# A change to a kernel

A Trainium2 kernel in raw Bass. Each change is traced through the code before it is run; then its result is given, and at the end why.

## The inputs

From the reference program:

~~~python
D_MODEL = 1024
BATCH = 1
SEQ = 256
DEPTH = 1
DEC_BATCH = 8
DEC_SEQ = 4
PAST_LEN = 2048
PAGE_SIZE = 128
CHUNK = 128
A_GROUPS = 8
A_WIDTH = D_MODEL
A_GROUP_DIM = A_WIDTH // A_GROUPS
CONV_CH = D_MODEL
CONV_WIDTH = 31
N_EXPERTS = 32
TOP_K = 4
D_EXPERT = D_MODEL
SWIGLU_LIMIT = 7.0
SWIGLU_ALPHA = 1.702
EXPERT_BLOCK = 128
EPS = 1e-5
PROJ_COLS = 2 * A_WIDTH + 2 * CONV_CH + 2 * D_MODEL
kernel_name = "gated_chunk_gmlp_conformer_moe_step"
_drawn_inputs = setup_inputs
def setup_inputs(seed: int = 0) -> dict:
    key = jax.random.key(seed)
    ks = iter(jax.random.split(key, 40))
    def nrm(shape, scale):
        return jax.random.normal(next(ks), shape, jnp.float32) * scale
    L, D, E, F = DEPTH, D_MODEL, N_EXPERTS, D_EXPERT
    return {
        "x_prompt": nrm((BATCH, SEQ, D), 1.0),
        "x_sample": nrm((DEC_BATCH, DEC_SEQ, D), 1.0),
        "cache_conv": nrm((L, DEC_BATCH, CONV_WIDTH - 1, CONV_CH), 0.5),
        "norm_mix_g": 1.0 + nrm((L, D), 0.02),
        "w_in": nrm((L, D, PROJ_COLS), D ** -0.5),
        "ln_v_g": 1.0 + nrm((L, A_WIDTH), 0.02),
        "ln_v_b": nrm((L, A_WIDTH), 0.02),
        "w_spatial": nrm((L, A_GROUPS, CHUNK, CHUNK), CHUNK ** -0.5),
        "b_spatial": 1.0 + nrm((L, A_GROUPS, CHUNK), 0.02),
        "w_branch_a": nrm((L, A_WIDTH, D), A_WIDTH ** -0.5),
        "conv_w": nrm((L, CONV_WIDTH, CONV_CH), CONV_WIDTH ** -0.5),
        "conv_b": nrm((L, CONV_CH), 0.02),
        "ln_conv_g": 1.0 + nrm((L, CONV_CH), 0.02),
        "ln_conv_b": nrm((L, CONV_CH), 0.02),
        "w_branch_b": nrm((L, CONV_CH, D), CONV_CH ** -0.5),
        "b_branch_b": nrm((L, D), 0.02),
        "b_gate_a": nrm((L, D), 0.02),
        "b_gate_b": nrm((L, D), 0.02),
        "w_out": nrm((L, D, D), D ** -0.5),
        "norm_ffn_g": 1.0 + nrm((L, D), 0.02),
        "w_router": nrm((L, D, E), D ** -0.5),
        "b_router": nrm((L, E), 0.01),
        "w_up": nrm((L, E, D, 2 * F), D ** -0.5),
        "b_up": nrm((L, E, 2 * F), 0.02),
        "w_down": nrm((L, E, F, D), F ** -0.5),
        "b_down": nrm((L, E, D), 0.02),
        "norm_final_g": 1.0 + nrm((D,), 0.02),
    }
def setup_inputs(seed=0):
    import zlib
    import numpy as np
    out = dict(_drawn_inputs(seed))
    spreads = {}
    factors = {'b_gate_a': 3.257, 'b_up': 5.465, 'b_down': 6.231, 'norm_final_g': 2.784}
    for name, (base, spread) in spreads.items():
        noise = np.random.default_rng([zlib.crc32(name.encode()), seed]).standard_normal(out[name].shape)
        drawn = base * np.exp(spread * noise) if base else spread * noise
        out[name] = __import__('jax').numpy.asarray(drawn.astype(out[name].dtype))
    for name, factor in factors.items():
        out[name] = (out[name] * factor).astype(out[name].dtype)
    return out
~~~

## The kernel

This version passes the check below. Parts that the changes do not touch are left out, as marked.

~~~python
import concourse.bass as bass
from concourse import mybir
from contextlib import ExitStack
F32 = mybir.dt.float32
I32 = mybir.dt.int32
ALU = mybir.AluOpType
ACT = mybir.ActivationFunctionType
AX = mybir.AxisListType
P = 128
D = 1024
KC = D // P
SEQ = 256
DB, DS = 8, 4
NS = DB * DS
T = SEQ + NS
NT = 3
ROWS = [P, P, NS]
W = 31
HIST = W - 1
SEG = HIST + DS
CB = HIST + SEQ + DB * SEG
G = 8
NE = 32
TOPK = 4
BLK = NE
QN = P // BLK
MAX_ROUNDS = -(-T // BLK)
MAX_ITEMS = NE + (T * TOPK) // BLK
COLUMN_MAX = MAX_ROUNDS * NE * NE - 1
FIXED = 2
SPREAD = 19
ROUND_BITS = 15 * NE
SLOTS = 12
SLOT = 2048
UP_SLOTS = 8
DOWN_SLOTS = SLOTS - UP_SLOTS
PARKED = 6
MIX_BLOCKS = 36
FILLS = MIX_BLOCKS // SLOTS
EPS = 1e-5
LIMIT = 7.0
ALPHA = 1.702
ABSENT = 4096.0
SENTINEL = 3.0e38
def token_slices(tt):
    return slice(tt * P, tt * P + ROWS[tt])
# ... lines 47 to 50 left out
        src = w_in[0, :, start:start + 256]
# ... lines 52 to 54 left out
        src = w_in[0, :, start:start + 256]
    elif n < 32:
        w = [w_b, w_a][(n - 24) // 4]
        src = w[0, :, (n % 4) * 256:(n % 4) * 256 + 256]
# ... lines 59 to 61 left out
def hybrid_layer(nc, a, out):
    with ExitStack() as ctx:
        def sb(name, shape, dt=F32):
            return ctx.enter_context(nc.sbuf_tensor(name, shape, dt))
        def sem(name):
            return ctx.enter_context(nc.semaphore(name))
        ring = sb("ring", [P, SLOTS, SLOT])
        xt = sb("xt", [P, 2, D])
        xq = sb("xq", [P, 256])
        stage = sb("stage", [P, NT, D])
# ... lines 72 to 74 left out
        ones = sb("ones", [P, P])
        below = sb("below", [P, P])
        slot_ids = sb("slot_ids", [P, MAX_ROUNDS * BLK + BLK])
# ... lines 78 to 84 left out
        WT = sb("WT", [P, G, P])
        WS = sb("WS", [NS, G, NS])
        bmask = sb("bmask", [NS, DB])
        same_row = sb("same_row", [P, QN, NS])
        below_q = sb("below_q", [NS, QN, NS])
        rep4 = sb("rep4", [DS, DB, DS])
        tmpc = sb("tmpc", [P, 2, T])
# ... lines 92 to 106 left out
        big = sb("big", [P, KC * CB])
        R1 = sb("R1", [P, KC * T])
        R2 = sb("R2", [P, KC * T])
        R3 = sb("R3", [P, KC * T])
        R4 = sb("R4", [P, KC * T])
        def view(t, c):
            return t[:, :].rearrange("p (c t) -> p c t", c=c)
# ... lines 114 to 132 left out
        def carve(region, n, rows=P):
            lo = pos[region]
            pos[region] = lo + n
            assert pos[region] <= regs[region].shape[1]
            return regs[region][0:rows, lo:lo + n]
# ... lines 138 to 149 left out
        mask = carve("prod", NT * NE).rearrange("p (t e) -> p t e", t=NT)
        gates = carve("prod", NT * NE).rearrange("p (t e) -> p t e", t=NT)
        rankm = carve("prod", NT * NE).rearrange("p (t e) -> p t e", t=NT)
        need = carve("prod", MAX_ROUNDS - 1, NE)
        key_row, less = (carve("prod", NE, NE) for _ in range(2))
        placed = carve("prod", 2 * NE, NE)
        key_col, rank, place, blocks = (carve("prod", 1, NE) for _ in range(4))
        ends, started, begins = (carve("prod", NE) for _ in range(3))
        item_place, item_expert, item_begin, item_column = (carve("prod", 1) for _ in range(4))
        parked = (big[:, 0:SLOT], big[:, SLOT:2 * SLOT], R1[:, 0:SLOT], R2[:, 0:SLOT], R4[:, 0:SLOT], R3[:, 0:SLOT])
        fing = spb[:].rearrange("p g i -> p (g i)")
        fingq = R3[:, SLOT:SLOT + 256]
        stageq = stage[:, 2, 0:256]
        banks = ctx.enter_context(nc.psum_tensor("banks", [P, 8, 512], F32))
        bank = [banks[:, i, :] for i in range(8)]
        UP, TB, XB, DN = bank[0:4]
        low, high = banks[:, 0:4, :], banks[:, 4:8, :]
        row_out = (high[:, :, 0:256], high[:, :, 256:512])
        tail_out = (high[:, :, 0:256], low[:, :, 0:256])
# ... lines 169 to 171 left out
        parked_full = [sem(f"parked_full{k}") for k in range(PARKED)]
# ... lines 173 to 177 left out
        stored, v_stored, st_stored = sem("stored"), sem("v_stored"), sem("st_stored")
# ... lines 179 to 202 left out
        row_mask, wr_scaled, counted = sem("row_mask"), sem("wr_scaled"), sem("counted")
# ... lines 204 to 209 left out
        logits_ready, shifted, exped, routed, first_selected = (
            sem(n) for n in ("logits_ready", "shifted", "exped", "routed", "first_selected"))
        rank_ready, gT_ready, items_known = sem("rank_ready"), sem("gT_ready"), sem("items_known")
# ... lines 213 to 223 left out
        dve_step, act_step = sem("dve_step"), sem("act_step")
        NORM_MIX, GATE_A, GATE_B, B_B, CONV_B, LNC_G, LNC_B, NORM_FFN = range(8)
        vec_names = ["norm_mix_g", "b_gate_a", "b_gate_b", "b_branch_b", "conv_b", "ln_conv_g",
                     "ln_conv_b", "norm_ffn_g"]
        def col(v, c):
            return cols[:, v, c:c + 1]
        def make_link(eng, s):
            n = [0]
            def link(ins, base=None):
                n[0] += 1
                ins.then_inc(s, 1)
                eng.wait_ge(s, n[0] if base is None else base + n[0])
            link.count = n
            return link
        def mix_block_used(n):
            if n < 8:
                return c_proj, 2 * n + 2
            if n < 24:
                return proj, 2 * (n - 8) + 2
            if n < 32:
                return (yb_ready, ya_ready)[(n - 24) // 4], 2 * (n % 4) + 2
            return mo_ready, 5
        dev_inv = prod[:].rearrange("p b t k -> p (b t k)")[:, 0:T]
        def root(dst, src, scale, done=rooted):
            nc.scalar.activation(dst, src, ACT.Sqrt, bias=eps_col[0:src.shape[0], :], scale=scale
                                 ).then_inc(done, 1)
        def load_root_table():
            nc.scalar.activation(ss[:, 15:16], eps_col[:], ACT.Sqrt, bias=eps_col[:], scale=1.0)
        def copy_v(act, c):
            b = bank[4 + c % 2]
            act.wait_ge(v_transposed, c + 1)
            nc.scalar.copy(stage[:, 0:2, c * P:(c + 1) * P], b[:, 0:2 * P].rearrange("p (t d) -> p t d", t=2)
                           ).then_inc(v_rows, 1)
            nc.scalar.copy(stage[0:NS, 2, c * P:(c + 1) * P], b[0:NS, 2 * P:3 * P]).then_inc(v_rows, 1)
        def add_output(dve, rows, tt):
            dst = xt[:, tt, :].rearrange("p (q n) -> p q n", q=QN)
            nc.vector.tensor_tensor(dst, dst, rows, ALU.add).then_inc(y_added, 1)
        def add_quarters(dve, rows):
            nc.vector.tensor_tensor(xq[:], xq[:], rows, ALU.add).then_inc(y_added, 1)
        def turn_v(pe, tr, c):
            if c == 0:
                pe.wait_ge(gate_sig, KC)
                pe.wait_ge(glu_ready, KC)
            pe.wait_ge(act_evac, c + 1)
            if c >= 2:
                pe.wait_ge(v_rows, 2 * (c - 1))
            for tt in range(NT):
                ins = tr(bank[4 + c % 2][0:ROWS[tt], tt * P:(tt + 1) * P], tmpc[:, c % 2, token_slices(tt)])
            ins.then_inc(v_transposed, 1)
        block = ctx.enter_context(nc.Block())
        @block.sync
        def _(sp):
            def load(dst, src, done):
                sp.dma_start(dst, src).then_inc(done, 16)
            def load_block(n):
                if n >= SLOTS:
                    sp.wait_ge(*mix_block_used(n - SLOTS))
                load(ring[:, n % SLOTS, :].rearrange("p (k n) -> p k n", k=KC if n < 32 else 2),
                     mix_block_source(n, a["w_in"], a["w_branch_a"], a["w_branch_b"], a["w_out"]),
                     slot_full[n % SLOTS])
            for tt in range(2):
                load(xt[:, tt, :], a["x_prompt"][0, tt * P:(tt + 1) * P, :], x_in[tt])
            load(xs_rows, a["x_sample"].rearrange("b t d -> (b t) d"), x_in[2])
            for v, name in enumerate(vec_names[4:8]):
                load(vecrows[(4 + v) * KC:(5 + v) * KC, :], a[name][0].rearrange("(c p) -> c p", p=P), vec_in)
            for n in range(4):
                load_block(n)
            cache = a["cache_conv"][0].rearrange("b h c -> (b h) c")
            for h in range(2):
                load(cache_rows[:, h, :], cache[h * 4 * HIST:(h + 1) * 4 * HIST, :], cache_in)
            load(cw_rows, a["conv_w"][0], cw_in)
            load(bup_rows, a["b_up"][0], bup_in)
            load(wsp, a["w_spatial"][0].rearrange("g i j -> i g j"), wsp_in)
            for n in range(4, 8):
                load_block(n)
            load(lnv_g, a["ln_v_g"].to_broadcast([P, D]), lnv_in)
            load(lnv_b, a["ln_v_b"].to_broadcast([P, D]), lnv_in)
            load(wr[:], a["w_router"][0].rearrange("(k p) e -> p k e", p=P), wr_in)
            load(br[:], a["b_router"].to_broadcast([P, NE]), wr_in)
            for n in range(8, SLOTS):
                load_block(n)
            for q in range(QN):
                load(xq[q * NS:(q + 1) * NS, :], a["x_sample"].rearrange("b t d -> (b t) d")[:, q * 256:(q + 1) * 256],
# ... lines 307 to 312 left out
            def load_slot(e, k):
                if k < UP_SLOTS:
                    src = a["w_up"][0, bass.ds(e, 1), k * P:(k + 1) * P, :].rearrange("e p n -> (e p) n")
                    dst = ring[:, k, :]
                else:
                    j = k - UP_SLOTS
                    src = a["w_down"][0, bass.ds(e, 1), j * 256:(j + 1) * 256, :].rearrange(
                        "e (p h) n -> p (e h n)", p=P)
                    dst = ring[:, k, :]
                sp.dma_start(dst, src).then_inc(slot_full[k], 16)
            def load_parked(e, k):
                src = a["w_up"][0, bass.ds(e, 1), k * P:(k + 1) * P, :].rearrange("e p n -> (e p) n")
                sp.dma_start(parked[k], src).then_inc(parked_full[k], 16)
            def release_parked(before):
                for k in range(PARKED):
                    sp.wait_ge(up_used, before * UP_SLOTS + (k + 1))
                    sp.sem_inc(released, 1)
            def load_up_rest(e, before):
                for k in range(PARKED, UP_SLOTS):
                    sp.wait_ge(up_used, before * UP_SLOTS + (k + 1))
                    load_slot(e, k)
            def load_down(e, before):
                for j in range(DOWN_SLOTS):
                    sp.wait_ge(down_used, before * DOWN_SLOTS + (j + 1))
                    load_slot(e, UP_SLOTS + j)
            def load_parked_again(place, after, ks):
                for k in ks:
                    sp.wait_ge(slot_full[k], place * 16 + 16 * FILLS)
                    load_parked(after, k)
            for k in range(UP_SLOTS):
                sp.wait_ge(*mix_block_used(MIX_BLOCKS - SLOTS + k))
                load_slot(0, k)
            sp.wait_ge(ya_evac, 2 * KC)
            for k in range(PARKED - 1):
                load_parked(1, k)
            for k in range(UP_SLOTS, SLOTS):
                sp.wait_ge(*mix_block_used(MIX_BLOCKS - SLOTS + k))
                load_slot(0, k)
            load_parked(1, PARKED - 1)
            sp.wait_ge(before_known, 1)
            with sp.Fori(1, NE - 1) as place:
                before = sp.value_load(items_before[0:1, bass.ds(place - 1, 1)], min_val=0, max_val=MAX_ITEMS)
                here = sp.value_load(order[0:1, bass.ds(place, 1)], min_val=0, max_val=NE - 1)
# ... lines 356 to 375 left out
            sp.wait_ge(old_rows_stored, 16)
            sp.wait_ge(v_stored, 16)
            sp.wait_ge(st_stored, 16 * (1 + DB))
        @block.gpsimd
        def _(pool):
            nc.gpsimd.memset(cprompt[:, :, 0:HIST], 0.0).then_inc(history_zero, 1)
            nc.gpsimd.memset(ident[:], 0.0).then_inc(const_step, 1)
            nc.gpsimd.memset(ones[:], 1.0).then_inc(const_step, 1)
            nc.gpsimd.memset(below[:], 1.0).then_inc(const_step, 1)
            nc.gpsimd.memset(mean_w[:], 1.0 / D).then_inc(const_step, 1)
            nc.gpsimd.memset(bmask[:], 1.0).then_inc(const_step, 1)
            nc.gpsimd.memset(eps_col[:], EPS).then_inc(const_ready, 1)
            nc.gpsimd.iota(slot_ids[:], [[1, MAX_ROUNDS * BLK + BLK]], base=0, channel_multiplier=0,
                           allow_small_or_imprecise_dtypes=True).then_inc(const_step, 1)
            nc.gpsimd.iota(item_ids[:], [[0, 1]], base=0, channel_multiplier=1,
                           allow_small_or_imprecise_dtypes=True).then_inc(const_step, 1)
            nc.gpsimd.iota(key_bias[:], [[1, NE]], base=0, channel_multiplier=0,
                           allow_small_or_imprecise_dtypes=True).then_inc(order_step, 1)
            nc.gpsimd.memset(movable[:], 1.0).then_inc(order_step, 1)
            nc.gpsimd.memset(first_place[:], float(FIXED)).then_inc(order_step, 1)
            pool.wait_ge(const_step, 7)
            nc.gpsimd.affine_select(out=ident[:], in_=ident[:], compare_op=ALU.not_equal, fill=1.0, base=0,
                                    pattern=[[-1, P]], channel_multiplier=1).then_inc(const_ready, 1)
            nc.gpsimd.affine_select(out=below[:], in_=below[:], compare_op=ALU.is_gt, fill=0.0, base=0,
                                    pattern=[[1, P]], channel_multiplier=-1).then_inc(const_ready, 1)
            nc.gpsimd.affine_select(out=bmask[:], in_=bmask[:], compare_op=ALU.is_ge, fill=0.0, base=0,
                                    pattern=[[-DS, DB]], channel_multiplier=1).then_inc(const_step, 1)
            pool.wait_ge(const_step, 8)
            nc.gpsimd.affine_select(out=bmask[:], in_=bmask[:], compare_op=ALU.is_ge, fill=0.0, base=DS - 1,
                                    pattern=[[DS, DB]], channel_multiplier=-1).then_inc(const_ready, 1)
            pool.wait_ge(order_step, 3)
            nc.gpsimd.memset(key_bias[:, 0:FIXED], SENTINEL).then_inc(order_const, 1)
            nc.gpsimd.memset(movable[0:FIXED, :], 0.0).then_inc(order_const, 1)
            nc.gpsimd.tensor_copy(first_place[0:FIXED, :], item_ids[0:FIXED, :]).then_inc(order_const, 1)
            for r in range(NE - FIXED):
                p = (SPREAD * r + NE - FIXED - 1) % (NE - FIXED)
                ins = nc.gpsimd.memset(rank_at[:, p:p + 1], float(r))
            ins.then_inc(order_const, 1)
            pool.wait_ge(glu_ready, KC)
            nc.gpsimd.tensor_copy(glu_tail[:].rearrange("p c (b t) -> p c b t", b=DB),
                                  csample[:, :, :, HIST:SEG]).then_inc(tail_packed, 1)
            for_rows = a["cache_conv"][0, :, DS:HIST, :]
            pool.dma_start(out["conv_state_sample"][0, :, 0:HIST - DS, :], for_rows
                           ).then_inc(old_rows_stored, 16)
            pool.wait_ge(small_copied, 3)
            nc.gpsimd.affine_select(out=WT[:], in_=WT[:], compare_op=ALU.is_ge, fill=0.0, base=0,
                                    pattern=[[0, G], [1, P]], channel_multiplier=-1).then_inc(wt_masked, 1)
            pool.wait_ge(wr_in, 32)
            pool.wait_ge(evac_early, 1)
            nc.gpsimd.tensor_tensor(wr[:], wr[:], cols[:, NORM_FFN, :].unsqueeze(2).to_broadcast([P, KC, NE]), ALU.mult
                                    ).then_inc(wr_scaled, 1)
            for c in range(KC):
                if c >= 1:
                    pool.wait_ge(prod_used, c)
                for t in range(DS):
                    nc.gpsimd.tensor_tensor(prod[:, :, t, :], csample[:, c, :, t:t + W],
                                            convw[:, c:c + 1, :].to_broadcast([P, DB, W]), ALU.mult
                                            ).then_inc(prod_ready, 1)
            for e in range(1, NE):
                for k in range(PARKED):
                    pool.wait_ge(parked_full[k], 16 * e)
                    pool.wait_ge(released, (e - 1) * PARKED + k + 1)
                    for h in range(4):
                        ins = nc.gpsimd.tensor_copy(ring[:, k, h * 512:(h + 1) * 512], parked[k][:, h * 512:(h + 1) * 512])
                    ins.then_inc(slot_full[k], 16)
        @block.scalar
        def _(act):
            for v, name in enumerate(vec_names[0:4]):
                act.dma_start(vecrows[v * KC:(v + 1) * KC, :], a[name][0].rearrange("(c p) -> c p", p=P)
                              ).then_inc(vec_in, 16)
            act.wait_ge(pads_zero, 1)
            nc.scalar.activation(ss[:, 15:16], ss[:, 14:15], ACT.Sqrt)
            act.wait_ge(const_ready, 4)
# ... lines 449 to 465 left out
            for n in range(4 * KC):
# ... lines 467 to 469 left out
                if kind == 0:
                    if c < 2:
                        act.wait_ge(glu_ready, KC - 1 + c)
                    else:
                        act.wait_ge(v_transposed, c - 1)
                    nc.scalar.activation(tmpc[:, c % 2, :], src, ACT.Gelu).then_inc(act_evac, 1)
                    if c >= 1:
                        copy_v(act, c - 1)
                elif kind == 1:
                    if c == 0:
                        copy_v(act, KC - 1)
                    if c == 0:
                        act.wait_ge(small_copied, 3)
                    nc.scalar.activation(uT[:, c, :], src, ACT.Gelu).then_inc(act_evac, 1)
                    if c == 0:
                        for h in range(2):
# ... lines 486 to 491 left out
                                           ).then_inc(st_ready, 1)
                        act.wait_ge(st_ready, 4)
                        act.dma_start(out["conv_state_prompt"][0, 0], st_rows[0:HIST, 0, :]).then_inc(st_stored, 16)
                        for b in range(DB):
                            act.dma_start(out["conv_state_sample"][0, b, HIST - DS:HIST, :],
                                          st_rows[b * DS:(b + 1) * DS, 1, :]).then_inc(st_stored, 16)
                elif kind == 2:
                    if c == 0:
                        act.wait_ge(st_stored, 16 * (1 + DB))
                    if c == 2:
                        act.wait_ge(v_stats, 1)
                        root(ss[:, 8:10], mv[:, 0:2, 1], 1.0)
                        root(ss[0:NS, 10:11], mv[0:NS, 2, 1:2], 1.0)
                    nc.scalar.activation(gaT[:, c, :], src, ACT.Sigmoid, bias=col(GATE_A, c)).then_inc(act_evac, 1)
                else:
                    if c == 0:
                        act.wait_ge(v_normed, NT)
                        act.wait_ge(centered, 1)
                        nc.scalar.activation(sq, conv, ACT.Square).then_inc(sq_ready, 1)
                    if c == 4:
                        act.wait_ge(var_ready, 1)
                        root(dev_inv, bank[5][:, 0:T], 1.0)
                    nc.scalar.activation(gbT[:, c, :], src, ACT.Sigmoid, bias=col(GATE_B, c)).then_inc(act_evac, 1)
            act.wait_ge(v_normed, NT)
            act.dma_start(out["chunk_v_sample"].rearrange("l b t d -> (l b t) d"), stage[0:NS, 2, :]
                          ).then_inc(v_stored, 16)
            act.wait_ge(conv_normed, 1)
            for c in range(KC):
# ... lines 520 to 522 left out
            def take_turned(tt, h):
                act.wait_ge(x2_transposed, 2 * tt + h + 1)
                nc.scalar.copy(hT[:, 4 * h:4 * h + 4, token_slices(tt)], bank[1 + h][:, :].rearrange("p (k t) -> p k t", k=4)
                               ).then_inc(h2T_ready, 1)
            def square_rows(tt):
                act.wait_ge(x2_ready, 2 * tt + 2)
                nc.scalar.activation(stage[:, tt, :], xt[:, tt, :], ACT.Square, accum_out=ss[:, tt:tt + 1]
                                     ).then_inc(squared2, 1)
                act.wait_ge(squared2, tt + 1)
                root(ss[:, 4 + tt:5 + tt], ss[:, tt:tt + 1], 1.0 / D, rooted2)
# ... lines 533 to 541 left out
            take_turned(1, 1)
            act.wait_ge(v_stored, 16)
            act.wait_ge(x2_ready, 5)
            nc.scalar.activation(stageq, xq[:], ACT.Square, accum_out=ss[:, 2:3]).then_inc(quarters_squared, 1)
# ... lines 546 to 557 left out
            def take_rows(i):
                act.wait_ge(gathered, i + 1)
                nc.scalar.copy(xg, XB[:, 0:256]).then_inc(rows_ready, 1)
            def take_raw(i):
                act.wait_ge(up_used, i * UP_SLOTS + UP_SLOTS)
                nc.scalar.copy(raw, UP[:, :]).then_inc(raw_ready, 1)
            def finish(i):
                act.wait_ge(g1_ready, i + 1)
                nc.scalar.activation(sg.rearrange("p (c t) -> p c t", c=4), lin.rearrange("p (c t) -> p c t", c=4)[:, :, 0:64],
                                     ACT.Sigmoid, scale=ALPHA).then_inc(sig_ready, 1)
                act.wait_ge(combT_turned, i + 1)
                nc.scalar.copy(combT, TB[:, 0:T]).then_inc(combT_ready, 1)
                act.wait_ge(down_used, i * DOWN_SLOTS + DOWN_SLOTS)
                nc.scalar.copy(out_sb, DN[:, 0:256]).then_inc(out_ready, 1)
# ... lines 572 to 595 left out
        def _(dve):
            link = make_link(dve, dve_step)
            V = nc.vector
# ... lines 599 to 636 left out
            def select(column):
                rank0 = column // NE & ROUND_BITS
                expert = column // NE & (NE - 1)
                for tt in range(NT):
                    ins = V.tensor_scalar(sel[:, tt, :], slot_ids[:, bass.ds(rank0, BLK)],
                                          rankm[:, tt, bass.ds(expert, 1)], None, ALU.is_equal)
                ins.then_inc(sel_ready, 1)
            def select_weighted(column):
                rank0 = column // NE & ROUND_BITS
                expert = column // NE & (NE - 1)
                for tt in range(NT):
                    ins = V.tensor_scalar(comb[:, tt], slot_ids[:, bass.ds(rank0, BLK)].unsqueeze(1).to_broadcast([P, QN, BLK]),
                                          rankm[:, tt, bass.ds(expert, 1)], gates[:, tt, bass.ds(expert, 1)],
                                          ALU.is_equal, ALU.mult)
                ins.then_inc(comb_ready, 1)
            def take_x(i):
                dve.wait_ge(rows_turned, i + 1)
                V.tensor_tensor(xT, XB[:, 256:512].rearrange("p (k t) -> p k t", k=KC),
                                cols[:, NORM_FFN, :].unsqueeze(2).to_broadcast([P, KC, BLK]), ALU.mult
                                ).then_inc(xT_ready, 1)
            def gate(c):
                dve.wait_ge(gate_sig, c + 1)
                val = bank[4 * (c // 2 % 2) + c % 2]
                V.tensor_tensor(cprompt[:, c, HIST:HIST + SEQ], val[:, 0:SEQ], tmpc[:, c % 2, 0:SEQ], ALU.mult)
                V.tensor_tensor(csample[:, c, :, HIST:SEG], val[:, SEQ:T].rearrange("p (b t) -> p b t", b=DB),
                                tmpc[:, c % 2, SEQ:T].rearrange("p (b t) -> p b t", b=DB), ALU.mult
                                ).then_inc(glu_ready, 1)
# ... lines 664 to 676 left out
            def convolve_sample(c):
                dve.wait_ge(prod_ready, DS * (c + 1))
                tail = conv[:, c, SEQ:T]
                V.tensor_reduce(tail, prod[:].rearrange("p b t k -> p (b t) k"), AX.X, ALU.add
                                ).then_inc(prod_used, 1)
                dve.wait_ge(prod_used, c + 1)
                V.tensor_scalar(tail, tail, col(CONV_B, c), None, ALU.add).then_inc(conv_done, 1)
# ... lines 684 to 761 left out
            def add_mixed(tt, h):
                dve.wait_ge(mo_ready, 2 * tt + h + 1)
                dst = xt[:, tt, h * 512:(h + 1) * 512]
                V.tensor_tensor(dst, dst, bank[4 + 2 * tt + h][:, :], ALU.add).then_inc(x2_ready, 1)
            def keep_rows(tt):
                dve.wait_ge(rooted2, tt + 1)
                col2 = ss[:, 4 + tt:5 + tt]
                V.reciprocal(col2, col2).then_inc(inverted2, 1)
                dve.wait_ge(inverted2, tt + 1)
                if tt < 2:
                    V.tensor_scalar(stage[:, tt, :], xt[:, tt, :], col2, None, ALU.mult).then_inc(rows_kept, 1)
            def route(tt):
                r = ROWS[tt]
                dve.wait_ge(logits_ready, tt + 1)
                link(V.scalar_tensor_tensor(lx[0:r, tt, 0:NE], bank[(4, 6, 5)[tt]][0:r, 0:NE], ss[0:r, 4 + tt:5 + tt],
                                            br[0:r], ALU.mult, ALU.add))
                link(V.max(top8[0:r, tt, :], lx[0:r, tt, 0:NE]))
                link(V.tensor_copy(want8[0:r, tt, 0:TOPK], top8[0:r, tt, 0:TOPK]))
                link(V.match_replace(lr[0:r, tt, :], want8[0:r, tt, :], lx[0:r, tt, :], -SENTINEL))
                link(V.tensor_tensor(mask[0:r, tt, :], lr[0:r, tt, 0:NE], lx[0:r, tt, 0:NE], ALU.not_equal))
                V.tensor_scalar(rankm[0:r, tt, :], mask[0:r, tt, :], ABSENT, -ABSENT, ALU.mult, ALU.add
                                ).then_inc(routed, 1)
            def select_first(tt):
                V.tensor_scalar(sel[:, tt, :], slot_ids[:, 0:BLK], rankm[:, tt, 0:1], None, ALU.is_equal
                                ).then_inc(first_selected, 1)
# ... lines 787 to 799 left out
            route(1)
            keep_rows(2)
            route(2)
            dve.wait_ge(rank_ready, 1)
            link(V.tensor_tensor(rankm[:, 0:2, :], rankm[:, 0:2, :], bank[7][:, 0:2 * NE].rearrange("p (t e) -> p t e", t=2),
                                 ALU.add))
            select_first(0)
            select_first(1)
            dve.wait_ge(rank_ready, 2)
            link(V.tensor_copy(rankm[:, 2, :], bank[5][:, NE:2 * NE]))
            select_first(2)
            V.tensor_tensor(gates[:], lx[:, :, 0:NE], top8[:, :, 0:1].to_broadcast([P, NT, NE]), ALU.subtract
                            ).then_inc(shifted, 1)
            dve.wait_ge(counted, 1)
            dve.wait_ge(order_const, 4)
            counts, count = DN[0:NE, 0:NE], DN[0:NE, NE:NE + 1]
            V.scalar_tensor_tensor(key_row, counts, float(NE), key_bias[:], ALU.mult, ALU.add)
            link(V.scalar_tensor_tensor(key_col, count, float(NE), item_ids[0:NE, :], ALU.mult, ALU.add))
            V.tensor_scalar(need, slot_ids[0:NE, BLK:MAX_ROUNDS * BLK:BLK], count, None, ALU.is_lt)
            link(V.tensor_scalar(less, key_row, key_col, None, ALU.is_lt))
            V.tensor_reduce(blocks, need, AX.X, ALU.add)
            link(V.tensor_reduce(rank, less, AX.X, ALU.add))
            link(V.scalar_tensor_tensor(less[:, 0:NE - FIXED], rank_at[:], rank, slot_ids[0:NE, 0:NE - FIXED],
                                        ALU.is_equal, ALU.mult))
            link(V.tensor_reduce(place, less[:, 0:NE - FIXED], AX.X, ALU.add))
# ... lines 825 to 832 left out
            V.tensor_scalar(n_bodies[:], ends[0:1, NE - 1:NE], 1.0, None, ALU.subtract)
            V.tensor_scalar(items_before[:], ends[0:1, :], 1.0, None, ALU.subtract).then_inc(before_known, 1)
            take_x(0)
            link(V.tensor_scalar(started, ends, item_ids[:, 0:1], None, ALU.is_le))
# ... lines 837 to 852 left out
            dve.wait_ge(list_turned, 1)
            V.tensor_copy(items[:], DN[0:1, 0:P]).then_inc(items_known, 1)
            dve.wait_ge(gates_kept, 1)
            for tt in range(NT):
# ... lines 857 to 866 left out
            def activate(i, column):
                dve.wait_ge(raw_turned, i + 1)
                bias = bupT[:, bass.ds(column // NE & (NE - 1), 1), :].rearrange("p e f -> p (e f)")
                V.tensor_tensor(lin.rearrange("p (f t) -> p f t", f=16), TB[:, :].rearrange("p (f t) -> p f t", f=16),
                                bias.unsqueeze(2).to_broadcast([P, 16, BLK]), ALU.add).then_inc(biased, 1)
                dve.wait_ge(biased, i + 1)
                V.tensor_scalar(lin3[:, :, 0:64], lin3[:, :, 0:64], LIMIT, None, ALU.min).then_inc(g1_ready, 1)
            def swish(i):
                V.tensor_scalar(lin3[:, :, 64:P], lin3[:, :, 64:P], LIMIT, -LIMIT, ALU.min, ALU.max).then_inc(u1_ready, 1)
                dve.wait_ge(g1_ready, i + 1)
                dve.wait_ge(sig_ready, i + 1)
                V.tensor_tensor(gs3, lin3[:, :, 0:64], sg3, ALU.mult).then_inc(gs_ready, 1)
                dve.wait_ge(u1_ready, i + 1)
                dve.wait_ge(gs_ready, i + 1)
                V.scalar_tensor_tensor(actT.rearrange("p c q t -> p c (q t)"), lin3[:, :, 64:P], 1.0, gs3, ALU.add, ALU.mult
                                       ).then_inc(act_ready, 1)
            def add_before(i, tt):
                dve.wait_ge(combined, i * NT + (tt + 1))
                add_output(dve, row_out[tt], tt) if tt < 2 else add_quarters(dve, DN[:, 256:512])
# ... lines 886 to 903 left out
            def scale_rows(tt):
                dve.wait_ge(rooted2, NT + 1 + tt)
                V.reciprocal(ss[:, 4 + tt:5 + tt], ss[:, 4 + tt:5 + tt]).then_inc(inverted3, 1)
                dve.wait_ge(inverted3, 1 + tt)
                dst, g = (xq[:], fingq) if tt == 2 else (xt[:, tt, :], fing)
                V.scalar_tensor_tensor(dst, dst, ss[:, 4 + tt:5 + tt], g, ALU.mult, ALU.mult).then_inc(y_ready, 1)
            dve.wait_ge(fing_in, 16 * (1 + QN))
            for tt in range(NT):
# ... lines 912 to 917 left out
        def _(pe):
            mm = nc.tensor.matmul
            def tr(dst, src):
                n = src.shape[0]
                return nc.tensor.transpose(dst, src, ident[0:n, 0:n])
# ... lines 923 to 930 left out
                pe.wait_ge(xs_ready, tt + 1)
                for c in range(KC):
                    if tt == 1 and c == KC - 1:
                        pe.wait_ge(evac_early, 1)
                    ins = tr(bank[c][:, tt * P:tt * P + r], stage[0:r, tt, c * P:(c + 1) * P])
                    if tt == 2:
                        ins.then_inc(x_transposed, 1)
            def keep_busy(n):
                for _ in range(n):
                    mm(TB[:, 0:NE], ones[:], below[:, 0:NE], start=True, stop=True)
            def sum_quarters(dst):
                mm(dst, same_row[:].rearrange("p q t -> p (q t)"), ss[:, 2:3], start=True, stop=True
                   ).then_inc(quarters_summed, 1)
            def gather():
                for tt in range(2):
                    gather_prompt(tt)
                gather_sample()
            def gather_prompt(tt):
                for q in range(QN):
                    mm(XB[q * BLK:(q + 1) * BLK, 0:256], sel[:, tt, :], stage[:, tt, q * 256:(q + 1) * 256],
                       start=tt == 0, stop=False)
            def gather_sample():
                for q in range(QN):
                    row = slice(q * NS, (q + 1) * NS)
                    ins = mm(XB[row, 0:256], sel[row, 2, :], stageq[row, :], start=False, stop=True)
                ins.then_inc(gathered, 1)
            def turn_rows(i):
                pe.wait_ge(rows_ready, i + 1)
                turned = XB[:, 256:512].rearrange("p (q h t) -> p h q t", q=QN, h=2)
                for h in range(2):
                    ins = tr(turned[:, h], xg[:, h * P:(h + 1) * P])
                ins.then_inc(rows_turned, 1)
            def combine(tt, rows):
                for q in range(QN):
                    ins = mm(rows[:, q, :],
                             combT[q * BLK:(q + 1) * BLK, tt * P:(tt + 1) * P],
                             out_sb[q * BLK:(q + 1) * BLK, :], start=True, stop=True)
                ins.then_inc(combined, 1)
            def combine_sample(dst):
                for q in range(QN):
                    row = slice(q * BLK, (q + 1) * BLK)
                    ins = mm(dst[row, :], combT[row, SEQ:T], out_sb[row, :], start=True, stop=True)
                ins.then_inc(combined, 1)
            def project(n, h, dst, src):
                w = ring[:, n % SLOTS, :].rearrange("p (k n) -> p k n", k=KC)
                if h == 0:
                    pe.wait_ge(slot_full[n % SLOTS], 16 * (n // SLOTS + 1))
                for k in range(KC):
                    if n == 0 and h == 0:
                        pe.wait_ge((hT_even, hT_odd)[k % 2], k // 2 + 1)
                    ins = mm(dst[:, 0:T], w[:, k, h * P:(h + 1) * P], src[:, k, :], start=k == 0, stop=k == KC - 1)
                return ins
# ... lines 983 to 1075 left out
            def wout(k):
                return ring[:, SLOTS - KC // 2 + k // 2, (k % 2) * D:(k % 2 + 1) * D]
            def mix_rows(tt, h):
                for k in range(KC):
                    if tt == 0 and h == 0:
                        pe.wait_ge(ya_evac, 2 * k + 2)
                        if k % 2 == 0:
                            pe.wait_ge(slot_full[SLOTS - KC // 2 + k // 2], 16 * FILLS)
                    ins = mm(bank[4 + 2 * tt + h][:, :], gaT[:, k, token_slices(tt)], wout(k)[:, h * 512:(h + 1) * 512],
                             start=k == 0, stop=k == KC - 1)
                ins.then_inc(mo_ready, 1)
            def mix_sample(ks):
                for k in ks:
                    for q in range(QN):
                        ins = mm(bank[0][q * NS:(q + 1) * NS, 0:256], gaT[:, k, SEQ:T], wout(k)[:, q * 256:(q + 1) * 256],
                                 start=k == 0, stop=k == KC - 1)
                return ins
            def turn_x2(tt, h):
                pe.wait_ge(x2_ready, 2 * tt + h + 1)
                if tt == 1:
                    pe.wait_ge(h2T_ready, h + 1)
                for k in range(4):
                    ins = tr(bank[1 + h][:, k * P:(k + 1) * P], xt[:, tt, h * 512 + k * P:h * 512 + (k + 1) * P])
                ins.then_inc(x2_transposed, 1)
            def logits(tt):
                for k in range(KC):
                    ins = mm(bank[(4, 6)[tt]][:, 0:NE], hT[:, k, token_slices(tt)], wr[:, k, :],
                             start=k == 0, stop=k == KC - 1)
                ins.then_inc(logits_ready, 1)
# ... lines 1105 to 1116 left out
            mix_sample(range(5, KC)).then_inc(mo_ready, 1)
            pe.wait_ge(h2T_ready, 4)
            logits(1)
            pe.wait_ge(x2_ready, 5)
            for h in range(2):
                ins = tr(bank[3][:, h * P:(h + 1) * P], xq[:, h * P:(h + 1) * P])
            ins.then_inc(x2_transposed, 1)
            pe.wait_ge(quarters_squared, 1)
            sum_quarters(bank[0][:, 256:257])
            keep_busy(3)
            pe.wait_ge(h2T_ready, 5)
            for k in range(KC):
                ins = mm(bank[5][0:NS, 0:NE], hT[:, k, SEQ:T], wr[:, k, :],
                         start=k == 0, stop=k == KC - 1)
            ins.then_inc(logits_ready, 1)
            keep_busy(3)
            pe.wait_ge(routed, 2)
            mm(bank[7][:, 0:NE], below[:], mask[:, 0, :], start=True, stop=True)
            mm(bank[7][:, NE:2 * NE], ones[:], mask[:, 0, :], start=True, stop=False)
            mm(bank[7][:, NE:2 * NE], below[:], mask[:, 1, :], start=False, stop=True).then_inc(rank_ready, 1)
            keep_busy(2)
            pe.wait_ge(routed, 3)
            for t2 in range(2):
                mm(bank[5][:, NE:2 * NE], ones[:], mask[:, t2, :], start=t2 == 0, stop=False)
            mm(bank[5][:, NE:2 * NE], below_q[:].rearrange("p q t -> p (q t)"), mask[0:NS, 2, :], start=False, stop=False)
            mm(bank[5][:, NE:2 * NE], same_row[0:NS].rearrange("p q t -> p (q t)"), rankm[0:NS, 2, :],
               start=False, stop=True).then_inc(rank_ready, 1)
            for t2 in range(2):
                mm(DN[:, 0:NE], ones[:], mask[:, t2, :], start=t2 == 0, stop=False)
            mm(DN[:, 0:NE], ones[0:NS, :], mask[0:NS, 2, :], start=False, stop=True)
            for t2 in range(2):
                mm(DN[0:NE, NE:NE + 1], mask[:, t2, :], ones[:, 0:1], start=t2 == 0, stop=False)
            mm(DN[0:NE, NE:NE + 1], mask[0:NS, 2, :], ones[0:NS, 0:1], start=False, stop=True).then_inc(counted, 1)
            for tt in range(2):
                pe.wait_ge(first_selected, tt + 1)
                pe.wait_ge(rows_kept, tt + 1)
                gather_prompt(tt)
            pe.wait_ge(first_selected, 3)
            pe.wait_ge(rows_kept, 3)
            gather_sample()
            pe.wait_ge(expert_placed, 1)
            mm(bank[6][:, 0:2 * NE], ones[0:NE, :], placed, start=True, stop=True).then_inc(order_summed, 1)
            keep_busy(3)
            turn_rows(0)
            keep_busy(3)
            def up(k, fills):
                pe.wait_ge(slot_full[k], fills)
                for g in range(4):
                    ins = mm(UP[g * BLK:(g + 1) * BLK, :], xT[:, k, :], ring[:, k, g * 512:(g + 1) * 512],
                             start=k == 0, stop=k == UP_SLOTS - 1)
                ins.then_inc(up_used, 1)
            def down(j, fills):
                pe.wait_ge(slot_full[UP_SLOTS + j], fills)
                for h in range(2):
                    f = 2 * j + h
                    for q in range(QN):
                        ins = mm(DN[q * BLK:(q + 1) * BLK, 0:256], actT[:, f % 4, f // 4, :],
                                 ring[:, UP_SLOTS + j, h * D + q * 256:h * D + (q + 1) * 256],
                                 start=f == 0, stop=f == KC - 1)
                ins.then_inc(down_used, 1)
            def turn_raw(i):
                pe.wait_ge(raw_ready, i + 1)
                pairs = raw.rearrange("t (b p h) -> t b h p", h=2, p=P)
                for c in range(4):
                    ins = tr(TB[:, c * P:(c + 1) * P], pairs[:, c // 2, c % 2])
                ins.then_inc(raw_turned, 1)
            def combine_before(i):
                pe.wait_ge(y_added, i * NT + 1)
                combine(1, row_out[1])
                combine_sample(DN[:, 256:512])
            def turn_weights(i):
                pe.wait_ge(comb_ready, i + 1)
                pe.wait_ge(biased, i + 1)
                for tt in range(NT):
                    r = ROWS[tt]
                    ins = tr(TB[:, tt * P:tt * P + r], comb[0:r, tt].rearrange("p q j -> p (q j)"))
                ins.then_inc(combT_turned, 1)
            pe.wait_ge(xT_ready, 1)
            for k in range(UP_SLOTS):
                up(k, 16 * (FILLS + 1))
                if k == 3:
                    pe.wait_ge(listed, 1)
                    tr(DN[0:1, 0:P], item_column).then_inc(list_turned, 1)
                if k == 5:
                    pe.wait_ge(gates_kept, 1)
# ... lines 1202 to 1255 left out
INPUTS = ["x_prompt", "x_sample", "cache_conv", "norm_mix_g", "w_in", "ln_v_g", "ln_v_b", "w_spatial", "b_spatial",
# ... lines 1257 to 1259 left out
OUTPUTS = {"y_prompt": (1, SEQ, D), "y_sample": (DB, DS, D), "conv_state_prompt": (1, 1, HIST, D),
           "conv_state_sample": (1, DB, HIST, D), "chunk_v_sample": (1, DB, DS, D)}
def kernel(**inputs):
# ... lines 1263 to 1267 left out
    for name in INPUTS:
        x = np.ascontiguousarray(inputs[name])
        arrays[f"in_{name}"] = x
        a[name] = nc.dram_tensor(f"in_{name}", x.shape, F32, kind="ExternalInput").ap()
    for name, shape in OUTPUTS.items():
        out[name] = nc.dram_tensor(f"out_{name}", shape, F32, kind="ExternalOutput").ap()
# ... lines 1274 to 1277 left out
~~~

## The check

Each version is built for the chip and then run in the instruction-level simulator with its race detector on. The run must end, and the outputs must be finite and agree with the reference within bounds. A version can fail by a data race, a semaphore race, a deadlock, NaN or inf, wrong values, a read of memory that it has not written, or a refusal by the build. The simulator fills memory that was never written with NaN and refuses most reads of bytes that still belong to an earlier tile. The race detector takes semaphore waits and drains, with what follows from them, as order. Queue order serves between TensorE's matmuls and transposes, except in the row-tile case below; on another engine it does not order a compute instruction's write after an earlier compute instruction's read, whatever the distance. It also counts as data races, when nothing orders them, two engines on one PSUM bank and 32-partition quadrant, reads included; two matmuls from different row tiles of one tiling mode into one bank and quadrant; and two Pool instructions in which different Q7 cores both read or both write the same 16 partitions, the cores being counted from each operand's start partition. A wait on an engine's compute instruction covers its earlier compute instructions. Most reads of SBUF or PSUM bytes last written under another tensor's name are refused, padding included.

## Change 1, to the kernel above

~~~diff
--- before.py
+++ after.py
@@ -34,7 +34,7 @@
 SLOT = 2048
 UP_SLOTS = 8
 DOWN_SLOTS = SLOTS - UP_SLOTS
-PARKED = 6
+PARKED = 7
 MIX_BLOCKS = 36
 FILLS = MIX_BLOCKS // SLOTS
 EPS = 1e-5
@@ -156,7 +156,14 @@
         key_col, rank, place, blocks = (carve("prod", 1, NE) for _ in range(4))
         ends, started, begins = (carve("prod", NE) for _ in range(3))
         item_place, item_expert, item_begin, item_column = (carve("prod", 1) for _ in range(4))
-        parked = (big[:, 0:SLOT], big[:, SLOT:2 * SLOT], R1[:, 0:SLOT], R2[:, 0:SLOT], R4[:, 0:SLOT], R3[:, 0:SLOT])
+        parked = (big[:, 0:SLOT], big[:, SLOT:2 * SLOT], R1[:, 0:SLOT], R2[:, 0:SLOT], R4[:, 0:SLOT], None, R3[:, 0:SLOT])
+        scattered = (stage[:, 2, 256:1024], tmpc[:].rearrange("p h t -> p (h t)")[:, 0:512], R1[:, SLOT:SLOT + 256],
+                     R2[:, SLOT:SLOT + 256], R4[:, SLOT:SLOT + 256])
+        def parked_pieces(k):
+            if parked[k] is not None:
+                return [(parked[k][:, h * 512:(h + 1) * 512], h * 512, 512) for h in range(4)]
+            starts = (0, 768, 1280, 1536, 1792)
+            return [(s, lo, s.shape[1]) for s, lo in zip(scattered, starts)]
         fing = spb[:].rearrange("p g i -> p (g i)")
         fingq = R3[:, SLOT:SLOT + 256]
         stageq = stage[:, 2, 0:256]
@@ -286,7 +293,7 @@
             load(xs_rows, a["x_sample"].rearrange("b t d -> (b t) d"), x_in[2])
             for v, name in enumerate(vec_names[4:8]):
                 load(vecrows[(4 + v) * KC:(5 + v) * KC, :], a[name][0].rearrange("(c p) -> c p", p=P), vec_in)
-            for n in range(4):
+            for n in range(2):
                 load_block(n)
             cache = a["cache_conv"][0].rearrange("b h c -> (b h) c")
             for h in range(2):
@@ -294,7 +301,7 @@
             load(cw_rows, a["conv_w"][0], cw_in)
             load(bup_rows, a["b_up"][0], bup_in)
             load(wsp, a["w_spatial"][0].rearrange("g i j -> i g j"), wsp_in)
-            for n in range(4, 8):
+            for n in range(2, 8):
                 load_block(n)
             load(lnv_g, a["ln_v_g"].to_broadcast([P, D]), lnv_in)
             load(lnv_b, a["ln_v_b"].to_broadcast([P, D]), lnv_in)
@@ -322,7 +329,11 @@
                 sp.dma_start(dst, src).then_inc(slot_full[k], 16)
             def load_parked(e, k):
                 src = a["w_up"][0, bass.ds(e, 1), k * P:(k + 1) * P, :].rearrange("e p n -> (e p) n")
-                sp.dma_start(parked[k], src).then_inc(parked_full[k], 16)
+                if parked[k] is not None:
+                    sp.dma_start(parked[k], src).then_inc(parked_full[k], 16)
+                else:
+                    for dst, lo, n in parked_pieces(k):
+                        sp.dma_start(dst, src[:, lo:lo + n]).then_inc(parked_full[k], 16)
             def release_parked(before):
                 for k in range(PARKED):
                     sp.wait_ge(up_used, before * UP_SLOTS + (k + 1))
@@ -343,6 +354,7 @@
                 sp.wait_ge(*mix_block_used(MIX_BLOCKS - SLOTS + k))
                 load_slot(0, k)
             sp.wait_ge(ya_evac, 2 * KC)
+            sp.wait_ge(v_stored, 16)
             for k in range(PARKED - 1):
                 load_parked(1, k)
             for k in range(UP_SLOTS, SLOTS):
@@ -433,10 +445,10 @@
                                             ).then_inc(prod_ready, 1)
             for e in range(1, NE):
                 for k in range(PARKED):
-                    pool.wait_ge(parked_full[k], 16 * e)
+                    pool.wait_ge(parked_full[k], 16 * e * (1 if parked[k] is not None else len(scattered)))
                     pool.wait_ge(released, (e - 1) * PARKED + k + 1)
-                    for h in range(4):
-                        ins = nc.gpsimd.tensor_copy(ring[:, k, h * 512:(h + 1) * 512], parked[k][:, h * 512:(h + 1) * 512])
+                    for piece, lo, n in parked_pieces(k):
+                        ins = nc.gpsimd.tensor_copy(ring[:, k, lo:lo + n], piece)
                     ins.then_inc(slot_full[k], 16)
         @block.scalar
         def _(act):
@@ -498,7 +510,7 @@
                 elif kind == 2:
                     if c == 0:
                         act.wait_ge(st_stored, 16 * (1 + DB))
-                    if c == 2:
+                    if c == 4:
                         act.wait_ge(v_stats, 1)
                         root(ss[:, 8:10], mv[:, 0:2, 1], 1.0)
                         root(ss[0:NS, 10:11], mv[0:NS, 2, 1:2], 1.0)
@@ -812,7 +824,7 @@
                             ).then_inc(shifted, 1)
             dve.wait_ge(counted, 1)
             dve.wait_ge(order_const, 4)
-            counts, count = DN[0:NE, 0:NE], DN[0:NE, NE:NE + 1]
+            counts, count = bank[5][0:NE, 2 * NE:3 * NE], DN[0:NE, 0:1]
             V.scalar_tensor_tensor(key_row, counts, float(NE), key_bias[:], ALU.mult, ALU.add)
             link(V.scalar_tensor_tensor(key_col, count, float(NE), item_ids[0:NE, :], ALU.mult, ALU.add))
             V.tensor_scalar(need, slot_ids[0:NE, BLK:MAX_ROUNDS * BLK:BLK], count, None, ALU.is_lt)
@@ -937,7 +949,7 @@
                         ins.then_inc(x_transposed, 1)
             def keep_busy(n):
                 for _ in range(n):
-                    mm(TB[:, 0:NE], ones[:], below[:, 0:NE], start=True, stop=True)
+                    mm(TB[:, 0:256], ones[:], slot_ids[:, 0:256], start=True, stop=True)
             def sum_quarters(dst):
                 mm(dst, same_row[:].rearrange("p q t -> p (q t)"), ss[:, 2:3], start=True, stop=True
                    ).then_inc(quarters_summed, 1)
@@ -1123,30 +1135,28 @@
             ins.then_inc(x2_transposed, 1)
             pe.wait_ge(quarters_squared, 1)
             sum_quarters(bank[0][:, 256:257])
-            keep_busy(3)
+            keep_busy(2)
             pe.wait_ge(h2T_ready, 5)
             for k in range(KC):
                 ins = mm(bank[5][0:NS, 0:NE], hT[:, k, SEQ:T], wr[:, k, :],
                          start=k == 0, stop=k == KC - 1)
             ins.then_inc(logits_ready, 1)
-            keep_busy(3)
+            keep_busy(2)
             pe.wait_ge(routed, 2)
             mm(bank[7][:, 0:NE], below[:], mask[:, 0, :], start=True, stop=True)
             mm(bank[7][:, NE:2 * NE], ones[:], mask[:, 0, :], start=True, stop=False)
             mm(bank[7][:, NE:2 * NE], below[:], mask[:, 1, :], start=False, stop=True).then_inc(rank_ready, 1)
-            keep_busy(2)
+            for t2 in range(2):
+                mm(bank[5][:, NE:3 * NE].rearrange("p (r e) -> p r e", r=2), ones[:],
+                   mask[:, t2:t2 + 1, :].to_broadcast([P, 2, NE]), start=t2 == 0, stop=False)
+            for t2 in range(2):
+                mm(DN[0:NE, 0:1], mask[:, t2, :], ones[:, 0:1], start=t2 == 0, stop=False)
             pe.wait_ge(routed, 3)
-            for t2 in range(2):
-                mm(bank[5][:, NE:2 * NE], ones[:], mask[:, t2, :], start=t2 == 0, stop=False)
             mm(bank[5][:, NE:2 * NE], below_q[:].rearrange("p q t -> p (q t)"), mask[0:NS, 2, :], start=False, stop=False)
             mm(bank[5][:, NE:2 * NE], same_row[0:NS].rearrange("p q t -> p (q t)"), rankm[0:NS, 2, :],
-               start=False, stop=True).then_inc(rank_ready, 1)
-            for t2 in range(2):
-                mm(DN[:, 0:NE], ones[:], mask[:, t2, :], start=t2 == 0, stop=False)
-            mm(DN[:, 0:NE], ones[0:NS, :], mask[0:NS, 2, :], start=False, stop=True)
-            for t2 in range(2):
-                mm(DN[0:NE, NE:NE + 1], mask[:, t2, :], ones[:, 0:1], start=t2 == 0, stop=False)
-            mm(DN[0:NE, NE:NE + 1], mask[0:NS, 2, :], ones[0:NS, 0:1], start=False, stop=True).then_inc(counted, 1)
+               start=False, stop=False)
+            mm(bank[5][:, 2 * NE:3 * NE], ones[0:NS, :], mask[0:NS, 2, :], start=False, stop=True).then_inc(rank_ready, 1)
+            mm(DN[0:NE, 0:1], mask[0:NS, 2, :], ones[0:NS, 0:1], start=False, stop=True).then_inc(counted, 1)
             for tt in range(2):
                 pe.wait_ge(first_selected, tt + 1)
                 pe.wait_ge(rows_kept, tt + 1)
@@ -1156,9 +1166,9 @@
             gather_sample()
             pe.wait_ge(expert_placed, 1)
             mm(bank[6][:, 0:2 * NE], ones[0:NE, :], placed, start=True, stop=True).then_inc(order_summed, 1)
-            keep_busy(3)
+            keep_busy(2)
             turn_rows(0)
-            keep_busy(3)
+            keep_busy(2)
             def up(k, fills):
                 pe.wait_ge(slot_full[k], fills)
                 for g in range(4):
~~~

### Trace

1. The hunks, in order.
- `PARKED` 6 to 7: one more `parked_full` semaphore, longer loops in `release_parked` and the Pool copy loop, and a shorter `load_up_rest`.
- `parked[5]` becomes `None`. It is replaced by five `scattered` pieces in `stage[:, 2, 256:1024]`, `tmpc`, and the tails of `R1`, `R2`, `R4`. `R3[:, 0:SLOT]` moves to index 6.
- SP load order: blocks 2 and 3 now follow the cache and small loads.
- `load_parked` issues five DMAs on `parked_full[5]`.
- New `sp.wait_ge(v_stored, 16)` before the first parked loads.
- Pool waits `16 * e * 5` for k = 5 and copies by pieces.
- The ACT `root` calls on `ss[:, 8:11]` move from c == 2 to c == 4 of kind 2.
- `counts` moves to `bank[5][0:NE, 64:96]`, `count` to `DN[0:NE, 0:1]`.
- `keep_busy` writes `TB[:, 0:256]` (bank 1) from `slot_ids[:, 0:256]`, with smaller counts.
- PE: the prompt-tile sums into `bank[5][:, 32:96]` and `DN[0:NE, 0:1]` move ahead of `pe.wait_ge(routed, 3)`, and the `rank_ready` and `counted` increments move.

2. Shapes of the pieces. T = 288, so `R1`, `R2`, `R4` hold 8 × 288 = 2304 columns, and `SLOT + 256` = 2304 fits exactly. `tmpc` flattens to 576 columns, of which 512 are used. The widths 768, 512, 256, 256, 256 from starts 0, 768, 1280, 1536, 1792 end at 2048, so they cover the slot without gap. No tensor is added. `stageq` is `stage[:, 2, 0:256]` and `fingq` is the tail of `R3`, both apart from the pieces.

3. Semaphore counts. `parked_full[5]` gains 80 per expert. Pool waits for 80 at e = 1, 1200 at e = 15 and 2480 at e = 31. Could the next expert's DMAs fill an earlier count? `load_parked_again` waits `slot_full[k] >= place * 16 + 16 * FILLS`. The callers that give `place` are left out (lines 356 to 375). `released` waits run `(e - 1) * 7 + k + 1` against 7 increments per `release_parked`, which agree. `load_up_rest` now covers k = 7 only, and `slot_full[6]` gains its 16 from Pool in place of SP.

4. The new SP wait. ACT reads `stage[0:NS, 2, :]` in the `chunk_v_sample` store with `then_inc(v_stored, 16)`. SP now waits for that before it writes `stage[:, 2, 256:1024]`, which orders the store's read ahead of the overwrite. The store needs `v_normed` and the end of the `4 * KC` loop, whose blocks are below 24 and are issued before this wait, so no cycle shows. `tmpc` is last read in the printed lines by `turn_v`, and `v_transposed` precedes `copy_v`, which precedes the store on ACT. Whether `carve` places anything in the tails of `R1`, `R2`, `R4` is in left-out lines.

5. Load order and the moved `root`. Each block keeps its own `slot_full` semaphore and `load_block` has no wait below n = 12, so the counts are unchanged. The `root` pair still precedes the `var_ready` root of kind 3, so the order of `rooted` increments holds. Its consumer is left out.

6. `keep_busy`. `slot_ids` has 9 × 32 + 32 = 320 columns, so 0:256 is in bounds, and 256 fp32 columns fit bank 1. Its writer is the Pool `iota` on `const_step`, covered by `pool.wait_ge(const_step, 7)` (six increments from memsets and iota of `ident`, `ones`, `below`, `mean_w`, `bmask`, `slot_ids`, plus `item_ids`, make 7). The `affine_select` on `ident` follows that wait, and every PE transpose needs `ident`. ACT's reads of bank 1 in `take_turned` are covered by `h2T_ready >= 4` before the first printed call.

7. Bank 5 before the change. PE writes sample logits into `bank[5][0:NS, 0:NE]` and increments `logits_ready` to 3. DVE's `route(2)` waits for 3 and reads `bank[(4, 6, 5)[tt]][0:r, 0:NE]`, that is bank 5, partitions 0 to 31, quadrant 0. It ends with `routed` reaching 3. In the passing code every later write to bank 5 stood behind `pe.wait_ge(routed, 3)`, and that wait covered the read.

8. Bank 5 after the change. The PE sequence is: logits matmuls, `keep_busy(2)`, `pe.wait_ge(routed, 2)`, three matmuls into bank 7, then `mm(bank[5][:, NE:3 * NE]...)` for t2 = 0 and 1, and only afterwards `pe.wait_ge(routed, 3)`. That output spans 128 partitions, so it includes quadrant 0 of bank 5. Is DVE's read ordered before this write? `routed >= 2` is raised at the end of `route(1)`, and `route(2)` comes later on DVE, after `keep_rows(2)`, so the wait does not cover it. Is the write ordered before the read? `route(2)` waits only on `logits_ready >= 3`, raised by a matmul issued before these two. The next PE increments DVE waits on are `rank_ready` 1 and 2, both after `route(2)`. Columns 32:96 against 0:32 are disjoint, but the Trainium skill, "PSUM — Partial Sum Buffer", states that two engines on one bank and quadrant collide even at disjoint columns, and the check counts the same. Neither access is ordered against the other, on any schedule.

9. The values of the regrouped sums. The first matmul with `start=True` clears bits over bank 5 and leaves the logits data in place. Columns 32:64 receive ones·mask0, ones·mask1, then the `below_q` and `same_row` terms, and columns 64:96 receive the three mask sums. These match the old contents. The moving operand carries a step-0 broadcast dimension; the Trainium skill does not say whether that is refused. `DN[0:NE, 0:1]` sums three masks, and no `start=True` matmul into bank 3 stands between them.

10. Later places. The earlier reader of bank 3 (the turned `xq`) is apparently covered by `h2T_ready >= 5`, with its copy left out. After `rank_ready` 2, DVE reads bank 5 while PE writes only `DN`, and `counts` is read behind `counted`. The final K = 32 matmuls all start at partition 0, one row tile.

11. Weighing. The parked pieces close on the printed lines, and they rest partly on left-out code. The check could object to the broadcast operand or to the partial `stop`, but nothing printed shows it. The certain fault is step 8: the moved matmul into `bank[5][:, NE:3 * NE]` and DVE's read of `bank[5][0:32, 0:NE]` in `route(2)` share a bank and quadrant with no wait between them. The forecast is a data race, reported as a PSUM bank conflict.

Verdict before the run: it fails with a data race (chance of passing: 5 in 100).

### Result

The version failed with a data race.

~~~text
PsumBankConflict: PSUM bank conflict (core 0): DVE READ(banks) and the earlier PE WRITE(banks) both use PSUM bank 5, partitions 0-31, and nothing orders them: the earlier instruction is PE instruction #775 and engine DVE is only synchronized with PE instructions through #768.
Prior Instruction I-4324 :  PE Matmult out=[dt.float32@banks_set+2592:[[4096, 128], [1, 64]]] in=[dt.float32@prod_set+320:[[992, 128], [0, 2], [1, 32]], dt.float32@ones_set:[[128, 128], [1, 128]]] start_tensor_calc=False stop_tensor_calc=False tile_size=(128, 128) tile_position=(0, 0) 
Current Instruction I-3013 : DVE TensorScalarPtr wait:S[logits_ready]>=3 out=[dt.float32@prod_set+80:[[992, 32], [1, 32]]] in=[dt.float32@banks_set+2560:[[4096, 32], [1, 32]], dt.float32@ss_set+6:[[16, 32], [1, 1]], dt.float32@br_set:[[32, 32], [1, 32]]] op0=AluOpType.mult reverse0=False op1=AluOpType.add reverse1=False apply_transpose=False is_tensor_scalar_addr=False is_scalar_tensor_tensor=True is_tensor_tensor_scan=False negate_second_output=False  update:S[dve_step]++1
~~~

## Trying a fix

Step 8 found it: PE #775 writes bank 5, partitions 0-31, columns 32:96, against DVE's read in `route(2)`, ordered only through PE #768. The early sums need a bank already released: `routed >= 2` covers `route(0)`'s read of bank 4, so the hoist can stay.

~~~diff
--- before.py
+++ after.py
@@ -819,5 +819,5 @@
             select_first(1)
             dve.wait_ge(rank_ready, 2)
-            link(V.tensor_copy(rankm[:, 2, :], bank[5][:, NE:2 * NE]))
+            link(V.tensor_copy(rankm[:, 2, :], bank[4][:, NE:2 * NE]))
             select_first(2)
             V.tensor_tensor(gates[:], lx[:, :, 0:NE], top8[:, :, 0:1].to_broadcast([P, NT, NE]), ALU.subtract
@@ -825,5 +825,5 @@
             dve.wait_ge(counted, 1)
             dve.wait_ge(order_const, 4)
-            counts, count = bank[5][0:NE, 2 * NE:3 * NE], DN[0:NE, 0:1]
+            counts, count = bank[4][0:NE, 2 * NE:3 * NE], DN[0:NE, 0:1]
             V.scalar_tensor_tensor(key_row, counts, float(NE), key_bias[:], ALU.mult, ALU.add)
             link(V.scalar_tensor_tensor(key_col, count, float(NE), item_ids[0:NE, :], ALU.mult, ALU.add))
@@ -1148,13 +1148,13 @@
             mm(bank[7][:, NE:2 * NE], below[:], mask[:, 1, :], start=False, stop=True).then_inc(rank_ready, 1)
             for t2 in range(2):
-                mm(bank[5][:, NE:3 * NE].rearrange("p (r e) -> p r e", r=2), ones[:],
+                mm(bank[4][:, NE:3 * NE].rearrange("p (r e) -> p r e", r=2), ones[:],
                    mask[:, t2:t2 + 1, :].to_broadcast([P, 2, NE]), start=t2 == 0, stop=False)
             for t2 in range(2):
                 mm(DN[0:NE, 0:1], mask[:, t2, :], ones[:, 0:1], start=t2 == 0, stop=False)
             pe.wait_ge(routed, 3)
-            mm(bank[5][:, NE:2 * NE], below_q[:].rearrange("p q t -> p (q t)"), mask[0:NS, 2, :], start=False, stop=False)
-            mm(bank[5][:, NE:2 * NE], same_row[0:NS].rearrange("p q t -> p (q t)"), rankm[0:NS, 2, :],
+            mm(bank[4][:, NE:2 * NE], below_q[:].rearrange("p q t -> p (q t)"), mask[0:NS, 2, :], start=False, stop=False)
+            mm(bank[4][:, NE:2 * NE], same_row[0:NS].rearrange("p q t -> p (q t)"), rankm[0:NS, 2, :],
                start=False, stop=False)
-            mm(bank[5][:, 2 * NE:3 * NE], ones[0:NS, :], mask[0:NS, 2, :], start=False, stop=True).then_inc(rank_ready, 1)
+            mm(bank[4][:, 2 * NE:3 * NE], ones[0:NS, :], mask[0:NS, 2, :], start=False, stop=True).then_inc(rank_ready, 1)
             mm(DN[0:NE, 0:1], mask[0:NS, 2, :], ones[0:NS, 0:1], start=False, stop=True).then_inc(counted, 1)
             for tt in range(2):
~~~

Bank 4 holds the tile-0 logits, whose DVE read ends before `routed` reaches 2, so the early matmuls follow it. Both later readers stay behind `rank_ready` 2 and `counted`, and the whole accumulation moves together. Left-out code might use bank 4 in that interval, and the scattered parked pieces or the broadcast operand could hide another fault. These risks look smaller than the closed one. Chance of passing: 82 in 100.

The patched version passed the check.

The run confirms that the patched version passes; it was not run on a chip. The patch cures the fault: the early sums no longer share a bank with `route(2)`'s read, and the hoist stays whole. Nothing is given up. Another place to mend is the moved pair itself, put back behind `pe.wait_ge(routed, 3)`, which would lose its early issue. That left-out code leaves bank 4 free there was a guess, and the checker found no conflict.

## Why change 1 failed

The rule, from the check and the Trainium skill, "PSUM — Partial Sum Buffer": two engines on one bank and quadrant need an order, even at disjoint columns. Before the change `pe.wait_ge(routed, 3)` gave it, since it stood ahead of all the bank 5 writes that follow the sample logits.

By that page, where the two accesses overlap in time on a chip, the run ends with status 1004 and some of the values that DVE reads can be wrong (not run).

The trace in hindsight. Step 8 decided it, naming the bank, the quadrant and both instructions that the message reports.

Step 10 is false in "PE writes only `DN`": `gather_prompt` can also write `XB` (bank 2) then, since `select_first(0)` and `select_first(1)` precede DVE's wait on `rank_ready` 2. Bank 5 is not involved, so the finding stands.

The patched version keeps the step-0 broadcast operand and the partial `stop`, so the build and the simulator accept both; on a chip they are not run. Steps 3, 4, 5, 6 and 10 rested partly on left-out lines, and the patched version shows no checker fault there. The trace named no second fault.

To carry over. When a matmul is hoisted above a semaphore wait, list the other engines' accesses to its output bank and quadrant, at any columns, and check that the waits still ahead of it cover each one or that the other side waits for it.
